# A change to a kernel

A Trainium2 kernel in Tile for eight cores. Each change is traced through the code before it is run; then its result is given, and at the end why.

## The inputs

From the reference program:

~~~python
D_MODEL = 1024
BATCH = 1
SEQ = 512
DEPTH = 1
PLE_DIM = 256
D_FF = 2816
GM_HEADS = 4
GM_HEAD_DIM = 128
GM_WIDTH = GM_HEADS * GM_HEAD_DIM
GM_CHUNK = 128
DN_HEADS = 4
DN_HEAD_DIM = 128
DN_WIDTH = DN_HEADS * DN_HEAD_DIM
DN_CHUNK = 64
N_DIR = 2
CONV_WIDTH = 5
MIX_WIDTH = GM_WIDTH + DN_WIDTH
EPS = 1e-6
SPLITS = (GM_WIDTH, 2 * GM_WIDTH, 2 * GM_WIDTH + 3 * DN_WIDTH, 2 * GM_WIDTH + 4 * DN_WIDTH,
          2 * GM_WIDTH + 4 * DN_WIDTH + N_DIR * DN_HEADS)
IN_COLS = 2 * GM_WIDTH + 4 * DN_WIDTH + 2 * N_DIR * DN_HEADS
kernel_name = 'hybrid_gmlp_gdn_macaron_encoder'
_drawn_inputs = setup_float32
def setup_float32(seed: int = 0) -> dict:
    key = jax.random.key(0)
    ks = jax.random.split(key, 32)
    f32 = jnp.float32
    L = DEPTH
    def nrm(i, shape, scale):
        return jax.random.normal(ks[i], shape, f32) * scale
    def gain(i, shape):
        return 1.0 + nrm(i, shape, 0.05)
    x = nrm(0, (BATCH, SEQ, D_MODEL), 1.0)
    p = nrm(1, (DEPTH, BATCH, SEQ, PLE_DIM), 1.0)
    a_log = jnp.log(jax.random.uniform(ks[13], (L, N_DIR, DN_HEADS), f32, 1.0, 16.0))
    dt = jnp.exp(jax.random.uniform(ks[14], (L, N_DIR, DN_HEADS), f32, math.log(1e-3), math.log(1e-1)))
    dt_bias = dt + jnp.log(-jnp.expm1(-dt))
    return {
        'x': x,
        'p': p,
        'ffn1_norm': gain(2, (L, D_MODEL)),
        'ffn1_w_gate': nrm(3, (L, D_MODEL, D_FF), D_MODEL ** -0.5),
        'ffn1_w_up': nrm(4, (L, D_MODEL, D_FF), D_MODEL ** -0.5),
        'ffn1_w_down': nrm(5, (L, D_FF, D_MODEL), D_FF ** -0.5),
        'mix_norm': gain(6, (L, D_MODEL)),
        'w_in': nrm(7, (L, D_MODEL, IN_COLS), D_MODEL ** -0.5),
        'gm_ln_g': gain(8, (L, GM_HEADS, GM_HEAD_DIM)),
        'gm_ln_b': nrm(9, (L, GM_HEADS, GM_HEAD_DIM), 0.02),
        'gm_ws': nrm(10, (L, GM_HEADS, GM_CHUNK, GM_CHUNK), GM_CHUNK ** -0.5),
        'gm_bs': 1.0 + nrm(11, (L, GM_HEADS, GM_CHUNK), 0.1),
        'dn_conv_w': nrm(12, (L, CONV_WIDTH, 3 * DN_WIDTH), CONV_WIDTH ** -0.5),
        'dn_a_log': a_log,
        'dn_dt_bias': dt_bias,
        'dn_out_norm': gain(15, (L, DN_HEAD_DIM)),
        'w_out': nrm(16, (L, MIX_WIDTH, D_MODEL), MIX_WIDTH ** -0.5),
        'ffn2_norm': gain(17, (L, D_MODEL)),
        'ffn2_w_gate': nrm(18, (L, D_MODEL, D_FF), D_MODEL ** -0.5),
        'ffn2_w_up': nrm(19, (L, D_MODEL, D_FF), D_MODEL ** -0.5),
        'ffn2_w_down': nrm(20, (L, D_FF, D_MODEL), D_FF ** -0.5),
        'ple_proj': nrm(21, (L, PLE_DIM, D_MODEL), PLE_DIM ** -0.5),
        'ple_norm': gain(22, (L, D_MODEL)),
        'ple_gate_norm': gain(23, (L, D_MODEL)),
        'ple_gate_w': nrm(24, (L, D_MODEL, D_MODEL), D_MODEL ** -0.5),
        'ple_gate_b': nrm(25, (L, D_MODEL), 0.02),
        'final_norm': gain(26, (D_MODEL,)),
    }
def setup_float32(seed=0):
    import zlib
    import numpy as np
    out = dict(_drawn_inputs(seed))
    spreads = {}
    factors = {'gm_ln_g': 3.47,
     'gm_ln_b': 8.0,
     'dn_out_norm': 3.674,
     'ffn2_norm': 3.811,
     'ple_norm': 10.168,
     'ple_gate_norm': 25.493,
     'ple_gate_b': 60.864}
    for name, (base, spread) in spreads.items():
        noise = np.random.default_rng([zlib.crc32(name.encode()), seed]).standard_normal(out[name].shape)
        drawn = base * np.exp(spread * noise) if base else spread * noise
        out[name] = __import__('jax').numpy.asarray(drawn.astype(out[name].dtype))
    for name, factor in factors.items():
        out[name] = (out[name] * factor).astype(out[name].dtype)
    return out
def setup_inputs():
    return {k: jnp.asarray(v).astype(jnp.bfloat16) for k, v in setup_float32(0).items()}
~~~

## The kernel

This version passes the check below. Parts that the changes do not touch are left out, as marked.

~~~python
import ml_dtypes
import numpy as np
import concourse.bass as bass
from concourse import mybir
AF = mybir.ActivationFunctionType
OP = mybir.AluOpType
BF = mybir.dt.bfloat16
F32 = mybir.dt.float32
I32 = mybir.dt.int32
GROUPS = [list(range(8))]
EPS = 1e-6
RB_MAGIC = 1597463007.0
def input_shard_spec():
    head = ("core_a", "core_b")
    every = ("core_a", "core_b", "hbm")
    return {
        "x": (None, every, None),
        "p": (None, None, every, None),
        "ffn1_w_gate": (None, None, every),
        "ffn1_w_up": (None, None, every),
        "ffn1_w_down": (None, every, None),
        "ffn2_w_gate": (None, None, every),
# ... lines 23 to 29 left out
def _tables():
# ... lines 31 to 34 left out
        before = (i[:, None] <= i[None, :]) if d == 0 else (i[:, None] >= i[None, :])
        strict = before & (i[:, None] != i[None, :])
        slots = [np.where(before, 0.0, -1e30), np.where(strict, 0.0, -1e30)]
        for hf in range(2):
            slots.append(before[hf * 64 + p64, :].astype(np.float64))
        for hf in range(2):
# ... lines 41 to 48 left out
        def compact(m):
            return np.concatenate([m[0:64, 0:64], m[64:128, 64:128]], axis=0)
# ... lines 51 to 59 left out
    bf = ml_dtypes.bfloat16
    return (np.stack(bts).astype(bf), np.stack(fts).astype(np.float32),
            np.eye(128).astype(bf), np.concatenate([np.eye(128, dtype=np.float32), sel], axis=1))
def kernel(tc, ins, outs):
    nc = tc.nc
    pid = nc.partition_id()
    head = pid // 2
    dirn = pid % 2
    tb_np, tf_np, id_np, cf_np = _tables()
    NB = tb_np.shape[2]
# ... lines 70 to 73 left out
    def after(dep, on):
        tc.add_manual_dep(
            dep.ins, on.ins.name,
            mybir.DependencyInfo(mybir.DependencyClass.Sync, mybir.DependencyReason.DATA),
            reason="order",
        )
    with tc.sbuf_pool(name="sb", bufs=1) as pool, tc.psum_pool(name="ps", bufs=8) as pp:
        cur = [pool]
        def T(name, shape, dt=BF, tag=None, bufs=None, pl=None):
            kw = {}
            if tag:
                kw = dict(tag=tag, bufs=bufs or 1)
            return (pl or cur[-1]).tile(shape, dt, name=name, **kw)
        def open_pool(name):
            cm = tc.tile_pool(name=name, bufs=1, reuse_waits="tile")
            cur.append(cm.__enter__())
            return cm
        def close_pool(cm):
            cur.pop()
            cm.__exit__(None, None, None)
        def PS(name, dt=F32):
            return pp.tile([128, 512 if dt == F32 else 1024], dt, name=name, tag="bank")
        V, S, G, PE, SY = nc.vector, nc.scalar, nc.gpsimd, nc.tensor, nc.sync
        every0 = [T(f"every0_{i}", [128, 8, 4, 64]) for i in range(2)]
        every1 = [T(f"every1_{i}", [128, 8, 4, 64]) for i in range(2)]
        every2 = every0
        gall = T("gall", [128, 8, 1, 16])
        frall = T("frall", [128, 8, 1, 1], F32)
        PIECES = ((0, 4), (4, 2), (6, 2))
        rs1 = [T(f"rs1_{i}", [128, 8, n, 64]) for i, (_, n) in enumerate(PIECES)]
        rs2 = rs1
        yrecv = T("yrecv", [128, 8, 2, 64])
        shared = [*[t[:] for t in every0], *[t[:] for t in every1], gall[:], frall[:], yrecv[:], *[t[:] for t in rs1]]
        with tc.collective(replica_groups=GROUPS, shared_outs=shared, sems=17) as cc, \
                tc.manual_schedule(engines={mybir.EngineType.Activation, mybir.EngineType.PE, mybir.EngineType.DVE, mybir.EngineType.Pool}):
            sem = iter(cc.sems)
            def gather(out, inp):
                s = next(sem)
                inc = cc.remote_dma_broadcast_einops(out, inp, remote_sem=s, repeat="R p a b -> S p R a b")
                cc.wait_inc(s, inc, acquire=[out])
            def alltoall(out, inp):
                s = next(sem)
                inc = cc.remote_dma_broadcast_einops(out, inp, remote_sem=s, rearrange="R p S a b -> S p R a b")
                cc.wait_inc(s, inc, acquire=[out])
            xown = T("xown", [64, 1024])
            SY.dma_start(out=xown[:], in_=ins["x"][0])
# ... lines 120 to 125 left out
            p1pool = cur[-1]
            w1g, w1u, w1d = T("w1g", [128, 8, 352]), T("w1u", [128, 8, 352]), T("w1d", [128, 3, 1024])
            cur.append(pool)
            SY.dma_start(out=w1g[:], in_=ins["ffn1_w_gate"][0].rearrange("(k p) c -> p k c", p=128))
            w1u_src = ins["ffn1_w_up"][0].rearrange("(k p) c -> p k c", p=128)
            SY.dma_start(out=w1u[:, 0:4, :], in_=w1u_src[:, 0:4, :])
            def load_ffn(g_, u_, d_, which):
                r = []
                if g_ is not None:
                    r.append(SY.dma_start(out=g_[:], in_=ins[f"ffn{which}_w_gate"][0].rearrange("(k p) c -> p k c", p=128)))
                if which == 1:
                    r.append(SY.dma_start(out=u_[:, 4:8, :], in_=w1u_src[:, 4:8, :]))
                else:
                    r.append(SY.dma_start(out=u_[:], in_=ins[f"ffn{which}_w_up"][0].rearrange("(k p) c -> p k c", p=128)))
                wd = ins[f"ffn{which}_w_down"][0]
                r.append(SY.dma_start(out=d_[:, 0:2, :], in_=wd[0:256, :].rearrange("(k p) c -> p k c", p=128)))
                r.append(SY.dma_start(out=d_[0:96, 2, :], in_=wd[256:352, :]))
                return r
            ones = T("ones", [128, 128])
            V.memset(ones[:], 1.0)
# ... lines 146 to 155 left out
            LNEXP, EXPTANH, SILU, GELU = "natural_log_exp_and_others", "exp_and_others", "silu_and_others", "gelu_apprx_tanh_and_others"
            table = S.preload_act_table_set
            def newton(v, n, name, iters=2):
# ... lines 159 to 164 left out
                for it in range(iters):
                    t = T(f"{name}_t{it}", [128, n], F32)
                    yn = T(f"{name}_y{it + 1}", [128, n], F32)
                    if n == 1:
                        V.tensor_scalar(t[:], y, y, hv[:], OP.mult, OP.mult)
                        V.tensor_scalar(yn[:], t[:], 1.5, y, OP.add, OP.mult)
                    else:
                        V.tensor_tensor(t[:], y, y, OP.mult)
                        V.scalar_tensor_tensor(t[:], t[:], -0.5, v, OP.mult, OP.mult)
                        V.scalar_tensor_tensor(yn[:], t[:], 1.5, y, OP.add, OP.mult)
                    y = yn[:]
                return y
            def rsqrt_act(src, n, scale, name):
                l = T(name + "_l", [128, n], F32)
                S.activation(l[:], src, AF.Ln, bias=epst[:], scale=scale)
                y = T(name + "_y", [128, n], F32)
                S.activation(y[:], l[:], AF.Exp, scale=-0.5)
                return y[:]
            def norm_T(parts, gcol, tag, out, before=None, wait=None, dest=None, hooks=(None, None)):
                sq = T("sq" + tag, [128, 8, 64])
                hg = T("hg" + tag, [128, 8, 64], F32)
                pn = PS("pn" + tag)
                def sums(d0, n):
                    for k in range(d0, d0 + n):
                        PE.matmul(pn[:, 0:64], ones[:], sq[:, k, :], start=k == 0, stop=k == 7)
                for i, (hp, d0, n) in enumerate(parts):
                    if before:
                        before(i)
                    if i == 1:
                        sums(*parts[0][1:])
                        if before:
                            before(2)
                    S.activation(sq[:, d0:d0 + n, :].rearrange("p k t -> p (k t)"), hp, AF.Square)
                    V.tensor_tensor(hg[:, d0:d0 + n, :], hp.rearrange("p (k t) -> p k t", k=n),
                                    gcol[:, d0:d0 + n].unsqueeze(2).to_broadcast([128, n, 64]), OP.mult)
                    if i == 0 and hooks[0]:
                        hooks[0]()
                sums(*parts[1][1:])
                if wait:
                    wait()
                y = rsqrt_act(pn[:, 0:64], 64, 1.0 / 1024, "nn" + tag)
                if hooks[1]:
                    hooks[1]()
                G.tensor_tensor(out[:, 6:8, :], hg[:, 6:8, :], y.unsqueeze(1).to_broadcast([128, 2, 64]), OP.mult)
                r = V.tensor_tensor(out[:, 0:4, :], hg[:, 0:4, :], y.unsqueeze(1).to_broadcast([128, 4, 64]), OP.mult)
                if dest:
                    gather(dest[0][:], out[:, 0:4, :])
                V.tensor_tensor(out[:, 4:6, :], hg[:, 4:6, :], y.unsqueeze(1).to_broadcast([128, 2, 64]), OP.mult)
                if dest:
                    gather(dest[1][:], out[:, 4:8, :])
                return r
            def warm(rhs, n, tag):
                pwm = PS("warm" + tag)
                for i in range(n):
                    PE.matmul(pwm[:, 0:rhs.shape[-1]], ones[:], rhs, start=True, stop=True)
            def hilo(parts, tag):
                hi, lo = T("hi" + tag, [128, 512]), T("lo" + tag, [128, 512])
                for hp, d0, n in parts:
                    cs = slice(d0 * 64, (d0 + n) * 64)
                    S.activation(hi[:, cs], hp, AF.Copy)
                    V.tensor_tensor(lo[:, cs], hp, hi[:, cs], OP.subtract)
                return hi, lo
            table(LNEXP)
            warm(ones[:], 20, "i")
# ... lines 229 to 235 left out
            n0 = T("n0", [128, 8, 64])
            n0op = norm_T([(px[0][:, 0:256], 0, 4), (px[1][:, 0:256], 4, 4)], col0[:], "x", n0, dest=every0, wait=lambda: warm(ones[:], 12, "j"))
            table(SILU)
            for dm in load_ffn(None, w1u, w1d, 1):
                after(dm, n0op)
            cols_r = T("cols_r", [40, 128])
# ... lines 242 to 245 left out
            for i in range(3):
                SY.dma_start(out=cols_r[25 + 5 * i:30 + 5 * i, :], in_=ins["dn_conv_w"][0, :, bass.ds(head * 128 + 512 * i, 128)])
            sc = T("sc", [128, 16])
            SY.dma_start(out=sc[:, 0:8], in_=ins["dn_a_log"][:, :, :].rearrange("o a b -> o (a b)").partition_broadcast(128).rearrange("p o d -> p (o d)"))
# ... lines 250 to 279 left out
            idc = T("idc", [128, 4, 64])
            def setup1(part):
                if part == 1:
                    for j in range(7, 15):
                        V.tensor_scalar(diag[:, j, :], ident, colv[:, 25 + j:26 + j], None, OP.mult)
                    return
                pc = PS("pc", BF)
                PE.transpose(pc[:, 0:40], cols_r[:], ident[0:40, 0:40])
                V.tensor_copy(colv[:], pc[:, 0:40])
                G.tensor_copy(idq[:], ident.unsqueeze(1).to_broadcast([128, 4, 128]))
                for hf in range(2):
                    hs = slice(hf * 64, (hf + 1) * 64)
                    G.tensor_copy(idc[hs, :, :], ident[hs, hs].unsqueeze(1).to_broadcast([64, 4, 64]))
                for j in range(7):
                    V.tensor_scalar(diag[:, j, :], ident, colv[:, 25 + j:26 + j], None, OP.mult)
# ... lines 295 to 299 left out
                V.tensor_scalar(hout[:], outn, 0.5, None, OP.mult)
            hout = T("hout", [128, 1], F32)
            FFW = ((0, 128), (128, 128), (256, 96))
            def merge_tail(wg, wu, eng, tag, pl):
                wm = T("wm" + tag, [128, 8, 192], pl=pl)
                for o, w_, a, n in ((0, wg, 256, 64), (128, wg, 320, 32), (64, wu, 256, 64), (160, wu, 320, 32)):
                    eng.tensor_copy(wm[:, :, o:o + n], w_[:, :, a:a + n])
                return wm
            def ffn(mov, wg, wu, wd, wm, dests, tag, mid=None):
                hT = T("hT" + tag, [128, 3, 512])
                SG = lambda i: T(f"sg{tag}{i}", [128, 512], F32, tag="sg", bufs=3, pl=pool)
                pgs = [PS(f"pg{tag}{f}") for f in range(2)]
                for kh in range(2):
                    for f in range(2):
                        for k in range(4 * kh, 4 * kh + 4):
                            PE.matmul(pgs[f][:], wg[:, k, f * 128:(f + 1) * 128], mov(k, 0, 8), start=k == 0, stop=k == 7)
                sgs = [SG(0), SG(1)]
                for f in range(2):
                    S.activation(sgs[f][:], pgs[f][:], AF.Silu)
                pA, pB, sA = PS("pA" + tag), PS("pB" + tag), SG(2)
                for k in range(8):
                    PE.matmul(pA[:], wm[:, k, 0:128], mov(k, 0, 8), start=k == 0, stop=k == 7)
                S.activation(sA[64:128, :], pA[0:64, :], AF.Silu)
                V.tensor_tensor(hT[0:64, 2, :], sA[64:128, :], pA[64:128, :], OP.mult)
                for k in range(8):
                    for hf in range(2):
                        PE.matmul(pB[hf * 64:(hf + 1) * 64, 0:256], wm[:, k, 128:192], mov(k, 4 * hf, 4 * hf + 4), start=k == 0, stop=k == 7)
# ... lines 327 to 332 left out
                for f in range(2):
# ... lines 334 to 336 left out
                    V.tensor_tensor(hT[:, f, :], sgs[f][:], pu[:], OP.mult)
                    if mid and f == 0:
                        mid(1)
                snds = [T(f"snd{tag}{piece}", [128, 8, n, 64], tag=f"snd{piece}", pl=pool) for piece, (_, n) in enumerate(PIECES)]
                pds = {}
                def down(dk, fs):
                    if dk not in pds:
                        pds[dk] = PS(f"pd{tag}{dk}")
                    if dk == 7:
                        pds[8] = PS(f"pd{tag}8")
                        for hf in range(2):
                            for f in fs:
                                m = FFW[f][1]
                                PE.matmul(pds[7 + hf][:, 0:256], wd[0:m, f, dk * 128:(dk + 1) * 128], hT[0:m, f, hf * 256:(hf + 1) * 256], start=f == 0, stop=f == 1)
                        return
                    for f in fs:
                        m = FFW[f][1]
                        PE.matmul(pds[dk][:], wd[0:m, f, dk * 128:(dk + 1) * 128], hT[0:m, f, :], start=f == 0, stop=f == 1)
                for dk in range(3):
                    down(dk, (0, 2))
                for piece, (d0, n) in enumerate(PIECES):
                    for q in range(n):
                        dk = d0 + q
                        down(dk, (1,) if dk < 3 else (0, 2, 1))
                        if dk == 7:
                            ev = S.activation(snds[piece][:, 0:4, q, :], pds[7][:, 0:256].rearrange("p (s t) -> p s t", s=4), AF.Copy)
                            V.tensor_copy(snds[piece][:, 4:8, q, :], pds[8][:, 0:256].rearrange("p (s t) -> p s t", s=4))
                            continue
                        src = pds[dk][:].rearrange("p (s t) -> p s t", s=8)
                        if q % 2:
                            ev = S.activation(snds[piece][:, :, q, :], src, AF.Copy)
                        else:
                            V.tensor_copy(snds[piece][:, :, q, :], src)
                    alltoall(dests[piece][:], snds[piece][:])
                return ev
            def reduce_piece(recv, prs, piece):
                d0, n = PIECES[piece]
                pr, o = prs[d0 // 4], (d0 % 4) * 64
                for r in range(8):
                    PE.matmul(pr[:, o:o + n * 64], halfid[:], recv[piece][:, r, :, :].rearrange("p a b -> p (a b)"),
                              start=False, stop=r == 7, skip_group_check=True)
            def reduce_norm(recv, prs, gcol, tag, out, wait, dest, hooks=(None, None)):
                parts = [(prs[0][:, 0:256], 0, 4), (prs[1][:, 0:256], 4, 4)]
                r = norm_T(parts, gcol, tag, out, lambda i: reduce_piece(recv, prs, i),
                           wait, dest, hooks)
                return parts, r
            cur.pop()
            wm1 = merge_tail(w1g, w1u, V, "1", p1pool)
            lastev = ffn(lambda k, a, b: every0[k // 4][:, a:b, k % 4, :], w1g, w1u, w1d, wm1, rs1, "a", setup1)
            close_pool(p1)
            plate = open_pool("plate")
            w2g, w2u, w2d = T("w2g", [128, 8, 352]), T("w2u", [128, 8, 352]), T("w2d", [128, 3, 1024])
            wout, plew, gw = T("wout", [128, 8, 1024]), T("plew", [128, 2, 1024]), T("gw", [128, 8, 1024])
            plen, fin = T("plen", [128, 512]), T("fin", [128, 512])
            gb_r = T("gb_r", [1, 1024])
            cur.append(pool)
            mids = []
            for j, off in ((3, 512), (4, 0)):
                mids.append(SY.dma_start(out=wz[:, j, :, :], in_=wi[:, :, bass.ds(head * 128 + off, 128)]))
            for dm in mids:
                after(dm, lastev)
            pr1 = [PS("pr1a"), PS("pr1b")]
            for dk in range(8):
# ... lines 400 to 402 left out
            n1 = T("n1", [128, 8, 64])
            h1p, n1op = reduce_norm(rs1, pr1, mixg, "m", n1, lambda: warm(n0[:].rearrange("p k t -> p (k t)"), 3, "sm"), every1)
            pab = PS("pab")
            for hf in range(2):
# ... lines 407 to 424 left out
            ghlop = V.tensor_tensor(ghl[64:128, 0, :], gv16[64:128, :], ghl[64:128, 0, :], OP.subtract)
            gather(gall[:], ghl[:])
            nmid = len(mids)
            mids.append(SY.dma_start(out=cf[:], in_=tabc[:, :]))
# ... lines 429 to 439 left out
            for hh in range(4):
                for k in range(8):
                    PE.matmul(pzg[:, hh * 64:(hh + 1) * 64], wzg[:, k, hh * 128:(hh + 1) * 128], n1[:, k, :], start=k == 0, stop=k == 7)
            S.activation(zg[:], pzg[:, 0:256], AF.Tanh, scale=0.5)
            warm(n1[:].rearrange("p k t -> p (k t)"), 1, "1")
            pm = open_pool("pm")
            pz = {}
            def zproj(j, ks):
                if j not in pz:
                    pz[j] = [PS(f"pz{j}a"), PS(f"pz{j}b")]
                for k in ks:
                    for hf in range(2):
                        PE.matmul(pz[j][hf][:, 0:256], wz[:, j, k, :], every1[k // 4][:, 4 * hf:4 * hf + 4, k % 4, :], start=k == 0, stop=k == 7)
            def zevac(j):
                r = V.tensor_copy(zp[j][:, 2:258], pz[j][0][:, 0:256])
                S.activation(zp[j][:, 258:514], pz[j][1][:, 0:256], AF.Copy)
                return r
            rows, pcv = [None] * 3, [None] * 3
            def conv(j, cs):
                if pcv[j] is None:
                    pcv[j] = PS(f"pcv{j}")
                grp = (1, 0, 2)[j]
                for c in cs:
                    for t in range(5):
                        PE.matmul(pcv[j][:, c * 128:(c + 1) * 128], zp[j][:, c * 128 + t:c * 128 + t + 128], diag[:, grp * 5 + t, :],
                                  start=t == 0, stop=t == 4)
            def silu2(j):
                rows[j] = T(f"rows{j}", [128, 4, 128])
                tw = T("tw", [128, 512], F32, tag="tw", bufs=2)
                S.activation(tw[:], pcv[j][:], AF.Tanh, scale=0.5)
                V.scalar_tensor_tensor(rows[j][:].rearrange("p c d -> p (c d)"), tw[:], 1.0, pcv[j][:], OP.add, OP.mult)
            def l2(r, nm):
                ss = l2_acts(r, nm)
                return l2_rest(r, nm, ss)
            def l2_acts(r, nm):
                jk = T("l2j" + nm, [128, 128], F32)
                ss = T("l2r" + nm, [128, 4], F32)
                for c in (2, 3):
                    S.activation(jk[:], r[:, c, :], AF.Square, accum_out=ss[:, c:c + 1])
                return ss
            def l2_rest(r, nm, ss):
                sq = T("l2s" + nm, [128, 2, 128], F32)
                V.tensor_tensor(sq[:], r[:, 0:2, :], r[:, 0:2, :], OP.mult)
                V.tensor_reduce(ss[:, 0:2], sq[:], mybir.AxisListType.X, OP.add)
                v = T("l2v" + nm, [128, 4], F32)
                V.tensor_scalar(ss[:], ss[:], 4 * EPS, None, OP.add)
                G.tensor_tensor(v[:], ss[:], nhalf[:], OP.pow)
                return v[:]
            def b4(col4):
                return col4.unsqueeze(2).to_broadcast([128, 4, 128])
            def scale4(out, in_, col4):
                for c in range(4):
                    V.tensor_scalar(out[:, c, :], in_[:, c, :], col4[:, c:c + 1], None, OP.mult)
            zproj(0, range(4))
            zproj(2, range(2))
            zproj(0, range(4, 8))
            n2h = T("n2h", [128, 8, 4, 64])
            col = dirn * 4 + head
            gs = T("gs", [128, 2, 8])
            V.tensor_copy(gs[:, 0, :].unsqueeze(2), gall[:, :, 0, bass.ds(col, 1)])
            V.tensor_copy(gs[:, 1, :].unsqueeze(2), gall[:, :, 0, bass.ds(col + 8, 1)])
            V.tensor_copy(n2h[:, 0:4].rearrange("p k s t -> p s k t"), every1[0][:, bass.ds(dirn * 4, 4), :, :])
            Mh = [tb[:, (2 + hf) * 128:(3 + hf) * 128] for hf in range(2)]
            Eh = [tb[:, (4 + hf) * 128:(5 + hf) * 128] for hf in range(2)]
            gb = T("gb", [128, 16, 128])
            G.tensor_copy(gb[:, 8:16, :], gs[:, 1, :].unsqueeze(2).to_broadcast([128, 8, 128]))
            pgc = PS("pgc")
            for hf in range(2):
                gh = gs[:, 0, :].rearrange("p (c h) -> p h c", h=2)[:, hf, :]
                bh = gs[:, 1, :].rearrange("p (c h) -> p h c", h=2)[:, hf, :]
                for slot, (lhs, rhs) in enumerate(((Mh[hf], gh), (ones[:], gh), (Eh[hf], bh))):
                    PE.matmul(pgc[:, slot * 4:slot * 4 + 4], lhs, rhs, start=hf == 0 and slot == 0, stop=hf == 1, skip_group_check=True)
            zev = zevac(0)
            V.tensor_copy(gb[:, 0:8, :], gs[:, 0, :].unsqueeze(2).to_broadcast([128, 8, 128]))
            E5 = T("E5", [128, 5, 4], F32)
            V.tensor_copy(E5[:, 0:3, :].rearrange("p a c -> p (a c)"), pgc[:, 0:12])
# ... lines 516 to 525 left out
            def decay(withb, slot, nm):
                pe = PS(nm)
                mask = tb[:, slot * 128:(slot + 1) * 128].unsqueeze(1).to_broadcast([128, 4, 128])
                PE.matmul(pe[:].rearrange("p (c m) -> p c m", c=4), ident, mask, start=True, stop=False, skip_group_check=True)
                for c in range(4):
                    o = pe[:, c * 128:(c + 1) * 128]
                    for hf in range(2):
                        PE.matmul(o, gb[:, 2 * c + hf, :], Mh[hf], start=False, stop=hf == 1 and not withb, skip_group_check=True)
                    if withb:
                        for hf in range(2):
                            PE.matmul(o, gb[:, 8 + 2 * c + hf, :], Eh[hf], start=False, stop=hf == 1, skip_group_check=True)
                return pe
            def dexp(dst, pe, cs):
                for c in cs:
                    S.activation(dst[:, c, :], pe[:, c * 128:(c + 1) * 128], AF.Exp, bias=ngc[:, c:c + 1])
# ... lines 541 to 547 left out
            kjk = T("kjk", [128, 128], F32)
            for c in (2, 3):
                S.activation(kjk[:], krow[:, c, :], AF.Square, accum_out=kss[:, c:c + 1])
            V.tensor_tensor(ksq[:], krow[:, 0:2, :], krow[:, 0:2, :], OP.mult)
            V.tensor_reduce(kss[:, 0:2], ksq[:], mybir.AxisListType.X, OP.add)
            dexp(DTb, pe2, (0,))
            kln, rkt = T("kln", [128, 4], F32), T("rkt", [128, 4], F32)
            S.activation(kln[:], kss[:], AF.Ln, bias=eps4[:])
            S.activation(rkt[:], kln[:], AF.Exp, scale=-0.5)
            rk = rkt[:]
            dexp(DTb, pe2, (1, 2, 3))
            zproj(1, range(8))
            V.tensor_copy(n2h[:, 4:8].rearrange("p k s t -> p s k t"), every1[1][:, bass.ds(dirn * 4, 4), :, :])
            dK, dQ, dE = T("dK", [128, 4, 128]), T("dQ", [128, 4, 128]), T("dE", [128, 4, 128])
            scale4(dK, idq, rk)
            nkb, kdc = T("nkb", [128, 4], F32), T("kdc", [128, 4], F32)
            for hf in range(2):
                V.tensor_copy(zp[1][:, 2 + 256 * hf:258 + 256 * hf], pz[1][hf][:, 0:256])
            V.scalar_tensor_tensor(nkb[:], rk, -1.0, beG, OP.mult, OP.mult)
            V.tensor_tensor(kdc[:], rk, ekd, OP.mult)
            DTc = T("DTc", [128, 4, 64])
            for hf in range(2):
                G.tensor_copy(DTc[hf * 64:(hf + 1) * 64, :, :], DTb[hf * 64:(hf + 1) * 64, :, hf * 64:(hf + 1) * 64])
            kd, R = T("kd", [128, 4, 128]), T("R", [128, 4, 256])
            G.tensor_tensor(kd[:], krow[:], b4(kdc[:]), OP.mult)
# ... lines 573 to 577 left out
            dexp(DT, pe1, (0, 1))
            S.activation(knT[:], pk[:], AF.Copy)
            dexp(DT, pe1, (2, 3))
            table(GELU)
# ... lines 582 to 587 left out
            def lev(l):
                return tb[:, 896 + l * 64:896 + (l + 1) * 64].unsqueeze(1).to_broadcast([128, 4, 64])
            D0 = T("D0", [128, 4, 64])
            V.scalar_tensor_tensor(D0[:], pdb[:, 512:768].rearrange("p (c m) -> p c m", c=4), -1.0, lev(6), OP.mult, OP.mult)
            pvs = []
            def f_pv(c):
                pvs.append(PS(f"pv{c}"))
                for k in range(8):
                    PE.matmul(pvs[c][:, 0:128], n2h[:, k, 2 * c:2 * c + 2, :].rearrange("p s t -> p (s t)"), wz[:, 3, k, :], start=k == 0, stop=k == 7)
            pkc = PS("pkc")
            for c in range(4):
# ... lines 599 to 619 left out
            QKT = T("QKT", [128, 4, 128])
# ... lines 621 to 625 left out
            def bank(nm):
                if nm not in banks:
                    banks[nm] = PS(nm)
                return banks[nm]
            tws = {}
            def f_tw(j):
                rows[j] = T(f"rows{j}", [128, 4, 128])
                tws[j] = T("tw", [128, 512], F32, tag="tw", bufs=2)
                S.activation(tws[j][:], pcv[j][:], AF.Tanh, scale=0.5)
            def f_rows(j):
                V.scalar_tensor_tensor(rows[j][:].rearrange("p c d -> p (c d)"), tws[j][:], 1.0, pcv[j][:], OP.add, OP.mult)
            def f_rv():
                G.tensor_tensor(R[:, :, 0:128], rows[2][:], b4(hbeta[:]), OP.mult)
            def f_gl():
                V.tensor_scalar(hbeta[:], beta, 0.5, None, OP.mult)
                V.tensor_scalar(gl12[:, 2:3], gl[:, 2:3], bcol, None, OP.mult)
                V.tensor_scalar(gl12[:, 3:4], gl[:, 1:2], bcol, None, OP.mult)
                V.scalar_tensor_tensor(gl12[:, 0:1], gl[:, 1:2], fcol, gl12[:, 2:3], OP.mult, OP.add)
                V.scalar_tensor_tensor(gl12[:, 1:2], gl[:, 2:3], fcol, gl12[:, 3:4], OP.mult, OP.add)
            hbeta, gl12 = T("hbeta", [128, 4], F32), T("gl12", [128, 4], F32)
            def f_gv(c):
                S.activation(gv[:, c * 128:(c + 1) * 128], pvs[c][:, 0:128], AF.Gelu_apprx_tanh)
            def f_pkk():
                for c in range(4):
                    cs = slice(c * 128, (c + 1) * 128)
                    PE.matmul(bank("pkk")[:, cs], knT[:, cs], knT[:, cs], start=True, stop=True)
            def f_d7():
                for c in range(4):
                    PE.transpose(pdb[:, c * 128:(c + 1) * 128], DT7[:, c, :], ident)
            def f_d7s():
                S.activation(D7[:].rearrange("p c m -> p (c m)"), pdb[:, 0:512], AF.Copy)
            def f_n7():
                V.scalar_tensor_tensor(N7[:], bank("pkk")[:].rearrange("p (c m) -> p c m", c=4), -1.0, D7[:], OP.mult, OP.mult)
            def f_stats(c):
                bst = T(f"bst{c}", [128, 6], F32)
                V.bn_stats(bst[:], gv[:, c * 128:(c + 1) * 128])
                V.bn_aggr(mv[:, c, :], bst[:])
            def f_lr():
                V.tensor_scalar(lr[:], mv[:, :, 1], EPS, None, OP.add)
                G.tensor_tensor(lr[:], lr[:], nhalf[:, 0:2], OP.pow)
            def f_ln_v():
                for c in range(2):
                    V.tensor_scalar(vt[:, c, :], gv[:, c * 128:(c + 1) * 128], mv[:, c, 0:1], lr[:, c:c + 1], OP.subtract, OP.mult)
            def f_ln_g():
                G.tensor_tensor(vt[:], vt[:], lng[:].unsqueeze(1).to_broadcast([128, 2, 128]), OP.mult)
                G.tensor_tensor(vln[:], vt[:], lnb_[:].unsqueeze(1).to_broadcast([128, 2, 128]), OP.add)
            def f_puu(ks):
                for k in ks:
                    PE.matmul(bank("puu")[:, 0:256], wz[:, 4, k, :], n2h[:, k, :, :], start=k == 0, stop=k == 7)
            def f_ws():
                pw = PS("pw", BF)
                PE.transpose(pw[:, 0:128], ws_r[:], ident)
                S.activation(wsT[:], pw[:, 0:128], AF.Copy)
            def f_kd():
                V.tensor_scalar(kdf[:], kd[:], fcol, None, OP.mult)
                V.tensor_scalar(kdb[:], kd[:], bcol, None, OP.mult)
            qs = {}
            def f_qa():
                jk = T("l2jq", [128, 128], F32)
                ss = qs["ss"] = T("l2rq", [128, 4], F32)
                for c in range(4):
                    S.activation(jk[:], rows[1][:, c, :], AF.Square, accum_out=ss[:, c:c + 1])
            def f_qb():
                ss, v = qs["ss"], T("l2vq", [128, 4], F32)
                V.tensor_scalar(ss[:], ss[:], 4 * EPS, None, OP.add)
                G.tensor_tensor(v[:], ss[:], nhalf[:], OP.pow)
                qs["rq"] = v[:]
            def f_qn():
                G.tensor_tensor(dQ[:], idq[:], b4(qs["rq"]), OP.mult)
                V.scalar_tensor_tensor(rqe[:], qs["rq"], 128.0 ** -0.5, eG, OP.mult, OP.mult)
            def zevac_v(j):
                for hf in range(2):
                    V.tensor_copy(zp[j][:, 2 + 256 * hf:258 + 256 * hf], pz[j][hf][:, 0:256])
            def f_dE():
                G.tensor_tensor(dE[:], idq[:], b4(rqe[:]), OP.mult)
            def f_pq():
                for c in range(4):
                    PE.matmul(bank("pq")[:, c * 128:(c + 1) * 128], rows[1][:, c, :], dQ[:, c, :], start=True, stop=True)
            def f_qnT():
                S.activation(qnT[:], bank("pq")[:], AF.Copy, scale=128.0 ** -0.5)
            def f_pqk():
                for c in range(4):
                    cs = slice(c * 128, (c + 1) * 128)
                    PE.matmul(bank("pqk")[:, cs], knT[:, cs], qnT[:, cs], start=True, stop=True)
            def f_qkt():
                V.tensor_tensor(QKT[:], bank("pqk")[:].rearrange("p (c m) -> p c m", c=4), DT[:], OP.mult)
            def z2(*ks):
                return lambda: zproj(2, ks)
            def call(f, *a):
                return lambda: f(*a)
# ... lines 716 to 725 left out
            CH = ((1, 2), (0, 3))
            hvs = [slice(hf * 64, (hf + 1) * 64) for hf in range(2)]
            XY = [XY1[:, :, 1:3, :], XY1[:, :, 0:4:3, :]]
            for l in range(2, 7):
                P = [None, None]
# ... lines 731 to 777 left out
            def f_sol(s_):
                for i in range(2):
                    PE.matmul(sol[s_][:, i * 256:(i + 1) * 256], ZTs[s_][:, i, :], tRs[s_][:, i, :], start=True, stop=True)
            def f_un(s_, j):
                S.activation(un[s_][:, :, j, :], sol[s_][:].rearrange("p (c j d) -> p c j d", c=2, j=2)[:, :, j, :], AF.Copy)
# ... lines 783 to 792 left out
            def uc(c):
                return un[where[c][0]][:, where[c][1], 0, :]
            def nwc(c):
                return un[where[c][0]][:, where[c][1], 1, :]
            S.activation(gu[:], bank("puu")[:, 0:256], AF.Gelu_apprx_tanh)
            AT = [T(f"AT{i}", [128, 128]) for i in range(2)]
# ... lines 799 to 807 left out
            QS = ((1, pQa, 0), (2, pQa, 1), (0, pQb, 0), (3, pQb, 1))
            def pq_mm(js):
                for j, (c, pQ, i) in enumerate(QS):
                    if j in js:
                        PE.matmul(pQ[:, i * 128:(i + 1) * 128], rows[1][:, c, :], dE[:, c, :], start=True, stop=False)
                        PE.matmul(pQ[:, i * 128:(i + 1) * 128], nwc(c), QKT[:, c, :], start=False, stop=True)
# ... lines 814 to 819 left out
            def step_a(nm, cf_, cb_):
                psts[nm] = PS(nm)
                PE.matmul(psts[nm][:, 0:128], kdf[:, cf_, :], uc(cf_), start=True, stop=False)
                PE.matmul(psts[nm][:, 0:128], kdb[:, cb_, :], uc(cb_), start=False, stop=False)
            def step_b(nm, i, s_in):
                PE.matmul(psts[nm][:, 0:128], AT[i][:], s_in[:], start=False, stop=True)
                so = T(nm + "s", [128, 128])
                S.activation(so[:], psts[nm][:, 0:128], AF.Copy)
                return so
# ... lines 829 to 839 left out
            OS = ((1, poi, 0), (2, poi, 1), (0, poo, 0), (3, poo, 1))
# ... lines 841 to 900 left out
            def wo(part, i):
                for dk in range(4 * i, 4 * i + 4):
                    for kt in range(4 * part, 4 * part + 4):
                        rhs = ygm[:, kt, :] if kt < 4 else ydn[:, kt - 4, :]
                        PE.matmul(ph[i][:, dk % 4 * 64:(dk % 4 + 1) * 64], wout[:, kt, dk * 128:(dk + 1) * 128], rhs,
                                  start=False, stop=kt == 7, skip_group_check=True)
# ... lines 907 to 909 left out
            php = [(ph[0][:, 0:256], 0, 4), (ph[1][:, 0:256], 4, 4)]
            norm_T(php, ffn2g, "f", n2, lambda i: wo(1, i) if i < 2 else None, dest=every2, wait=lambda: warm(h1hi[:], 4, "sf"))
            table(SILU)
            h2hi, h2lo = hilo(php, "2")
            warm(n2[:].rearrange("p k t -> p (k t)"), 6, "2")
            eh = T("eh", [128, 512], F32)
            ej, es = T("er_j", [128, 512], F32), T("er_s", [128, 1], F32)
            S.activation(ej[:], pe_[:], AF.Square, accum_out=es[:])
            def ple_norm(part):
                if part == 1:
                    return
                pes = PS("pes")
                PE.matmul(pes[:, 0:1], cf[:, 128:256], es[:], start=True, stop=True)
                ev, er = T("er_v", [128, 1], F32), T("er_y", [128, 1], F32)
                V.tensor_scalar(ev[:], pes[:, 0:1], 1.0 / 1024, EPS, OP.mult, OP.add)
                G.tensor_tensor(er[:], ev[:], nhalf[:, 0:1], OP.pow)
                V.tensor_scalar(eh[:], pe_[:], er[:], 0.5, OP.mult, OP.mult)
                G.tensor_tensor(eh[:], eh[:], plen[:], OP.mult)
            ffn(lambda k, a, b: every2[k // 4][:, a:b, k % 4, :], w2g, w2u, w2d, wm2, rs2, "b", ple_norm)
            pr2 = [PS("pr2a"), PS("pr2b")]
            for i in range(2):
                PE.matmul(pr2[i][:, 0:256], ident, h2hi[:, i * 256:(i + 1) * 256], start=True, stop=False, skip_group_check=True)
                PE.matmul(pr2[i][:, 0:256], ident, h2lo[:, i * 256:(i + 1) * 256], start=False, stop=False, skip_group_check=True)
            n3 = T("n3", [128, 8, 64])
            pgt, ph3 = [PS("pgta"), PS("pgtb")], [PS("ph3a"), PS("ph3b")]
            h3hi, h3lo = T("hi3", [128, 512]), T("lo3", [128, 512])
            pr3 = [pr2[0][:, 0:256], pr2[1][:, 0:256]]
            def hi3(hf):
                S.activation(h3hi[:, hf * 256:(hf + 1) * 256], pr3[hf], AF.Copy)
            def lo3(hf):
                cs = slice(hf * 256, (hf + 1) * 256)
                V.tensor_tensor(h3lo[:, cs], pr3[hf], h3hi[:, cs], OP.subtract)
            def hook0():
                hi3(0)
                lo3(0)
            def resid(hf, i):
                for q in (2 * i, 2 * i + 1):
                    for j, part in enumerate((h3hi, h3lo)):
                        dk = hf * 4 + q
                        PE.matmul(ph3[i][hf * 64:(hf + 1) * 64, q % 2 * 128:(q % 2 + 1) * 128], part[:, dk * 64:(dk + 1) * 64], ident, start=j == 0, stop=j == 1)
            def wait3():
                resid(0, 0)
                resid(0, 1)
                warm(h2hi[:], 2, "sp")
            reduce_norm(rs2, pr2, pleg, "p", n3, wait3, None, (hook0, lambda: hi3(1)))
            lo3(1)
            table(EXPTANH)
            def gate(i):
                for k in range(8):
                    for hf in range(2):
                        PE.matmul(pgt[i][hf * 64:(hf + 1) * 64, 0:256], n3[:, k, :], gw[:, k, hf * 512 + i * 256:hf * 512 + (i + 1) * 256], start=k == 0, stop=False)
                for hf in range(2):
                    PE.matmul(pgt[i][hf * 64:(hf + 1) * 64, 0:256], onerow[:, 0:64], gb_r[:, hf * 512 + i * 256:hf * 512 + (i + 1) * 256], start=False, stop=True)
            gate(0)
            resid(1, 0)
            gate(1)
            resid(1, 1)
            pfr = PS("pfr")
            fss = []
            for i in range(2):
                th, h4 = T(f"th{i}", [128, 256], F32), T(f"h4{i}", [128, 256], F32)
                fj, fs = T(f"fr_j{i}", [128, 256], F32), T(f"fr_s{i}", [128, 1], F32)
                S.activation(th[:], pgt[i][:, 0:256], AF.Tanh, scale=0.5)
                V.scalar_tensor_tensor(h4[:], th[:], 1.0, eh[:, i * 256:(i + 1) * 256], OP.add, OP.mult)
                V.tensor_tensor(h4[:], h4[:], ph3[i][:, 0:256], OP.add)
                fss.append((fj, h4, fs))
                fo = T(f"fo{i}", [128, 256])
                G.tensor_tensor(fo[:], h4[:], fin[:, i * 256:(i + 1) * 256], OP.mult) if i == 0 else V.tensor_tensor(fo[:], h4[:], fin[:, 256:512], OP.mult)
                gather(every1[i][:].rearrange("p r a b -> p r (a b)").unsqueeze(2), fo[:].unsqueeze(1))
            for i, (fj, h4, fs) in enumerate(fss):
                S.activation(fj[:], h4[:], AF.Square, accum_out=fs[:])
                PE.matmul(pfr[:, 0:1], cf[:, 128:256], fs[:], start=i == 0, stop=i == 1)
            fv, fr = T("fr_v", [128, 1], F32), T("fr_y", [128, 1, 1], F32)
            V.tensor_scalar(fv[:], pfr[:, 0:1], 1.0 / 1024, EPS, OP.mult, OP.add)
            G.tensor_tensor(fr[:, :, 0], fv[:], nhalf[:, 0:1], OP.pow)
            gather(frall[:], fr[:])
            for i in range(2):
                src = every1[i][:].rearrange("p r a b -> p r (a b)")
                fout = T(f"fout{i}", [128, 8, 256])
                for r in range(8):
                    if r < 5:
                        V.tensor_scalar(fout[:, r, :], src[:, r, :], frall[:, r, 0, :], None, OP.mult)
                    else:
                        S.activation(fout[:, r, :], src[:, r, :], AF.Copy, scale=frall[:, r, 0, :])
                for hf in range(2):
                    SY.dma_start(
                        out=outs[0][0].rearrange("(r t) d -> t r d", t=64)[:, :, hf * 512 + i * 256:hf * 512 + (i + 1) * 256],
                        in_=fout[hf * 64:(hf + 1) * 64, :, :])
            for dm in late:
                after(dm, zev)
            close_pool(pf)
            cur.pop()
            close_pool(plate)
~~~

## The check

Each version is built for the chip and then run in the instruction-level simulator with its race detector on. The run must end, and the outputs must be finite and agree with the reference within bounds. A version can fail by a data race, a semaphore race, a deadlock, NaN or inf, wrong values, a read of memory that it has not written, or a refusal by the build. The simulator fills memory that was never written with NaN and refuses most reads of bytes that still belong to an earlier tile. Tile gives a tile its slot at its first write; tiles of one tag take their slots in the order in which the code first writes them, while other ready work may be reordered; a deadlock over slots is found when the kernel is built. The race detector takes semaphore waits and drains, with what follows from them, as order. Queue order serves between TensorE's matmuls and transposes, except in the row-tile case below; on another engine it does not order a compute instruction's write after an earlier compute instruction's read, whatever the distance. It also counts as data races, when nothing orders them, two engines on one PSUM bank and 32-partition quadrant, reads included; two matmuls from different row tiles of one tiling mode into one bank and quadrant; and two Pool instructions in which different Q7 cores both read or both write the same 16 partitions, the cores being counted from each operand's start partition. A wait on an engine's compute instruction covers its earlier compute instructions. Most reads of SBUF or PSUM bytes last written under another tensor's name are refused, padding included.

## Change 1, to the kernel above

~~~diff
--- before.py
+++ after.py
@@ -94,8 +94,13 @@
         def PS(name, dt=F32):
             return pp.tile([128, 512 if dt == F32 else 1024], dt, name=name, tag="bank")
         V, S, G, PE, SY = nc.vector, nc.scalar, nc.gpsimd, nc.tensor, nc.sync
-        every0 = [T(f"every0_{i}", [128, 8, 4, 64]) for i in range(2)]
-        every1 = [T(f"every1_{i}", [128, 8, 4, 64]) for i in range(2)]
+        PARTS = ((0, 2), (2, 2), (4, 4))
+        every0 = [T(f"every0_{i}", [128, 8, n, 64]) for i, (_, n) in enumerate(PARTS)]
+        every1 = [T(f"every1_{i}", [128, 8, n, 64]) for i, (_, n) in enumerate(PARTS)]
+        gat0 = T("gat0", [128, 8, 4, 64])
+        def blk(every, k, a, b):
+            i = min(k // 2, 2)
+            return every[i][:, a:b, k - PARTS[i][0], :]
         every2 = every0
         gall = T("gall", [128, 8, 1, 16])
         frall = T("frall", [128, 8, 1, 1], F32)
@@ -103,8 +108,8 @@
         rs1 = [T(f"rs1_{i}", [128, 8, n, 64]) for i, (_, n) in enumerate(PIECES)]
         rs2 = rs1
         yrecv = T("yrecv", [128, 8, 2, 64])
-        shared = [*[t[:] for t in every0], *[t[:] for t in every1], gall[:], frall[:], yrecv[:], *[t[:] for t in rs1]]
-        with tc.collective(replica_groups=GROUPS, shared_outs=shared, sems=17) as cc, \
+        shared = [*[t[:] for t in every0], *[t[:] for t in every1], gall[:], frall[:], gat0[:], yrecv[:], *[t[:] for t in rs1]]
+        with tc.collective(replica_groups=GROUPS, shared_outs=shared, sems=20) as cc, \
                 tc.manual_schedule(engines={mybir.EngineType.Activation, mybir.EngineType.PE, mybir.EngineType.DVE, mybir.EngineType.Pool}):
             sem = iter(cc.sems)
             def gather(out, inp):
@@ -205,13 +210,18 @@
                 y = rsqrt_act(pn[:, 0:64], 64, 1.0 / 1024, "nn" + tag)
                 if hooks[1]:
                     hooks[1]()
-                G.tensor_tensor(out[:, 6:8, :], hg[:, 6:8, :], y.unsqueeze(1).to_broadcast([128, 2, 64]), OP.mult)
-                r = V.tensor_tensor(out[:, 0:4, :], hg[:, 0:4, :], y.unsqueeze(1).to_broadcast([128, 4, 64]), OP.mult)
+                def mul(e, a, b):
+                    return e.tensor_tensor(out[:, a:b, :], hg[:, a:b, :], y.unsqueeze(1).to_broadcast([128, b - a, 64]), OP.mult)
+                r = mul(V, 0, 2)
                 if dest:
-                    gather(dest[0][:], out[:, 0:4, :])
-                V.tensor_tensor(out[:, 4:6, :], hg[:, 4:6, :], y.unsqueeze(1).to_broadcast([128, 2, 64]), OP.mult)
+                    gather(dest[0][:], out[:, 0:2, :])
+                mul(G, 6, 8)
+                mul(V, 2, 4)
                 if dest:
-                    gather(dest[1][:], out[:, 4:8, :])
+                    gather(dest[1][:], out[:, 2:4, :])
+                mul(V, 4, 6)
+                if dest:
+                    gather(dest[2][:], out[:, 4:8, :])
                 return r
             def warm(rhs, n, tag):
                 pwm = PS("warm" + tag)
@@ -309,9 +319,9 @@
                 hT = T("hT" + tag, [128, 3, 512])
                 SG = lambda i: T(f"sg{tag}{i}", [128, 512], F32, tag="sg", bufs=3, pl=pool)
                 pgs = [PS(f"pg{tag}{f}") for f in range(2)]
-                for kh in range(2):
+                for d0, n in PARTS:
                     for f in range(2):
-                        for k in range(4 * kh, 4 * kh + 4):
+                        for k in range(d0, d0 + n):
                             PE.matmul(pgs[f][:], wg[:, k, f * 128:(f + 1) * 128], mov(k, 0, 8), start=k == 0, stop=k == 7)
                 sgs = [SG(0), SG(1)]
                 for f in range(2):
@@ -382,7 +392,7 @@
                 return parts, r
             cur.pop()
             wm1 = merge_tail(w1g, w1u, V, "1", p1pool)
-            lastev = ffn(lambda k, a, b: every0[k // 4][:, a:b, k % 4, :], w1g, w1u, w1d, wm1, rs1, "a", setup1)
+            lastev = ffn(lambda k, a, b: blk(every0, k, a, b), w1g, w1u, w1d, wm1, rs1, "a", setup1)
             close_pool(p1)
             plate = open_pool("plate")
             w2g, w2u, w2d = T("w2g", [128, 8, 352]), T("w2u", [128, 8, 352]), T("w2d", [128, 3, 1024])
@@ -449,7 +459,7 @@
                     pz[j] = [PS(f"pz{j}a"), PS(f"pz{j}b")]
                 for k in ks:
                     for hf in range(2):
-                        PE.matmul(pz[j][hf][:, 0:256], wz[:, j, k, :], every1[k // 4][:, 4 * hf:4 * hf + 4, k % 4, :], start=k == 0, stop=k == 7)
+                        PE.matmul(pz[j][hf][:, 0:256], wz[:, j, k, :], blk(every1, k, 4 * hf, 4 * hf + 4), start=k == 0, stop=k == 7)
             def zevac(j):
                 r = V.tensor_copy(zp[j][:, 2:258], pz[j][0][:, 0:256])
                 S.activation(zp[j][:, 258:514], pz[j][1][:, 0:256], AF.Copy)
@@ -498,7 +508,8 @@
             gs = T("gs", [128, 2, 8])
             V.tensor_copy(gs[:, 0, :].unsqueeze(2), gall[:, :, 0, bass.ds(col, 1)])
             V.tensor_copy(gs[:, 1, :].unsqueeze(2), gall[:, :, 0, bass.ds(col + 8, 1)])
-            V.tensor_copy(n2h[:, 0:4].rearrange("p k s t -> p s k t"), every1[0][:, bass.ds(dirn * 4, 4), :, :])
+            for i in range(2):
+                V.tensor_copy(n2h[:, 2 * i:2 * i + 2].rearrange("p k s t -> p s k t"), every1[i][:, bass.ds(dirn * 4, 4), :, :])
             Mh = [tb[:, (2 + hf) * 128:(3 + hf) * 128] for hf in range(2)]
             Eh = [tb[:, (4 + hf) * 128:(5 + hf) * 128] for hf in range(2)]
             gb = T("gb", [128, 16, 128])
@@ -557,7 +568,7 @@
             rk = rkt[:]
             dexp(DTb, pe2, (1, 2, 3))
             zproj(1, range(8))
-            V.tensor_copy(n2h[:, 4:8].rearrange("p k s t -> p s k t"), every1[1][:, bass.ds(dirn * 4, 4), :, :])
+            V.tensor_copy(n2h[:, 4:8].rearrange("p k s t -> p s k t"), every1[2][:, bass.ds(dirn * 4, 4), :, :])
             dK, dQ, dE = T("dK", [128, 4, 128]), T("dQ", [128, 4, 128]), T("dE", [128, 4, 128])
             scale4(dK, idq, rk)
             nkb, kdc = T("nkb", [128, 4], F32), T("kdc", [128, 4], F32)
@@ -925,7 +936,7 @@
                 G.tensor_tensor(er[:], ev[:], nhalf[:, 0:1], OP.pow)
                 V.tensor_scalar(eh[:], pe_[:], er[:], 0.5, OP.mult, OP.mult)
                 G.tensor_tensor(eh[:], eh[:], plen[:], OP.mult)
-            ffn(lambda k, a, b: every2[k // 4][:, a:b, k % 4, :], w2g, w2u, w2d, wm2, rs2, "b", ple_norm)
+            ffn(lambda k, a, b: blk(every2, k, a, b), w2g, w2u, w2d, wm2, rs2, "b", ple_norm)
             pr2 = [PS("pr2a"), PS("pr2b")]
             for i in range(2):
                 PE.matmul(pr2[i][:, 0:256], ident, h2hi[:, i * 256:(i + 1) * 256], start=True, stop=False, skip_group_check=True)
@@ -965,7 +976,7 @@
             gate(1)
             resid(1, 1)
             pfr = PS("pfr")
-            fss = []
+            fss, gat = [], (gat0, every1[2])
             for i in range(2):
                 th, h4 = T(f"th{i}", [128, 256], F32), T(f"h4{i}", [128, 256], F32)
                 fj, fs = T(f"fr_j{i}", [128, 256], F32), T(f"fr_s{i}", [128, 1], F32)
@@ -974,8 +985,8 @@
                 V.tensor_tensor(h4[:], h4[:], ph3[i][:, 0:256], OP.add)
                 fss.append((fj, h4, fs))
                 fo = T(f"fo{i}", [128, 256])
-                G.tensor_tensor(fo[:], h4[:], fin[:, i * 256:(i + 1) * 256], OP.mult) if i == 0 else V.tensor_tensor(fo[:], h4[:], fin[:, 256:512], OP.mult)
-                gather(every1[i][:].rearrange("p r a b -> p r (a b)").unsqueeze(2), fo[:].unsqueeze(1))
+                V.tensor_tensor(fo[:], h4[:], fin[:, i * 256:(i + 1) * 256], OP.mult)
+                gather(gat[i][:].rearrange("p r a b -> p r (a b)").unsqueeze(2), fo[:].unsqueeze(1))
             for i, (fj, h4, fs) in enumerate(fss):
                 S.activation(fj[:], h4[:], AF.Square, accum_out=fs[:])
                 PE.matmul(pfr[:, 0:1], cf[:, 128:256], fs[:], start=i == 0, stop=i == 1)
@@ -984,17 +995,21 @@
             G.tensor_tensor(fr[:, :, 0], fv[:], nhalf[:, 0:1], OP.pow)
             gather(frall[:], fr[:])
             for i in range(2):
-                src = every1[i][:].rearrange("p r a b -> p r (a b)")
-                fout = T(f"fout{i}", [128, 8, 256])
-                for r in range(8):
-                    if r < 5:
-                        V.tensor_scalar(fout[:, r, :], src[:, r, :], frall[:, r, 0, :], None, OP.mult)
-                    else:
-                        S.activation(fout[:, r, :], src[:, r, :], AF.Copy, scale=frall[:, r, 0, :])
-                for hf in range(2):
-                    SY.dma_start(
-                        out=outs[0][0].rearrange("(r t) d -> t r d", t=64)[:, :, hf * 512 + i * 256:hf * 512 + (i + 1) * 256],
-                        in_=fout[hf * 64:(hf + 1) * 64, :, :])
+                src = gat[i][:].rearrange("p r a b -> p r (a b)")
+                for q in range(2):
+                    fout = T(f"fout{i}{q}", [128, 4, 256])
+                    for r in range(4):
+                        row, scale = src[:, 4 * q + r, :], frall[:, 4 * q + r, 0, :]
+                        if r < (3, 2)[q]:
+                            V.tensor_scalar(fout[:, r, :], row, scale, None, OP.mult)
+                        elif q == 1 and r == 2:
+                            G.tensor_scalar(fout[:, r, :], row, scale, None, OP.mult)
+                        else:
+                            S.activation(fout[:, r, :], row, AF.Copy, scale=scale)
+                    for hf in range(2):
+                        SY.dma_start(
+                            out=outs[0][0].rearrange("(r t) d -> t r d", t=64)[:, 4 * q:4 * q + 4, hf * 512 + i * 256:hf * 512 + (i + 1) * 256],
+                            in_=fout[hf * 64:(hf + 1) * 64, :, :])
             for dm in late:
                 after(dm, zev)
             close_pool(pf)
~~~

### Trace

1. The diff, hunk by hunk.
 - Buffers: `every0` and `every1` go from two tiles of [128,8,4,64] to three with n = 2, 2, 4. `gat0` [128,8,4,64] and the helper `blk` are new.
 - `shared` gains `gat0[:]`, and `sems` goes from 17 to 20.
 - `norm_T`: four multiplies through `mul`, and three gathers in place of two. `r` is now the multiply of blocks 0:2, and the Pool multiply comes after the first gather.
 - `ffn`: the gate loop runs over `PARTS`. Both `ffn` calls and `zproj` index through `blk`.
 - `n2h`: blocks 0:4 are copied by two instructions, and blocks 4:8 come from `every1[2]`.
 - Final stage: receive buffers are `(gat0, every1[2])`, and both `fo` multiplies are on V.
 - Output: four `fout` tiles [128,4,256], one row of each q = 1 tile on Pool, and eight stores.

2. Semaphores. `gather` and `alltoall` each take one with `next(sem)`. Before: norms "x", "m", "f" take 2 each, which is 6; two ffns with 3 pieces take 6; `gall` 1, the final pair 2, `frall` 1. That is 16, and the remaining one fits `yrecv`, whose exchange is in an omitted part; 17 agrees with the constant. After: 9 + 6 + 1 + 2 + 1 + 1 = 20. Norm "p" passes `None` for `dest` and takes none. The iterator is exactly used up, and no semaphore serves two transfers, so increments of one exchange cannot meet the wait of another.

3. `blk`, by hand. k=0: i=0, index 0. k=1: i=0, index 1. k=2: i=1, index 2-2=0. k=3: i=1, index 1. k=4: i=min(2,2)=2, index 0. k=6: 6//2=3 is clamped to 2, index 2. k=7: index 3. Every index is below its tile's n, and `every[i][:, a:b, idx, :]` is [128, b-a, 64]. For `mov(k, 0, 8)` that is 512 moving columns; for `zproj` 4 × 64 = 256. Only the row step changes, from 256 to 128 elements in the small tiles, inside the partition.

4. What do the three gathers write? `dest[0]` receives `out[:, 0:2, :]`, blocks 0 and 1; `dest[1]` receives `out[:, 2:4, :]`; `dest[2]` receives `out[:, 4:8, :]`. Shapes are [128,2,64], [128,2,64] and [128,4,64] against [128,8,n,64]. This agrees with `PARTS` and with `blk`, so each k reads the block it names. All receive bytes of a tile are filled by its own gather: eight ranks times n blocks.

5. Is any block of `out` sent before it is written? Block ranges multiplied are 0:2 (V), 6:8 (G), 2:4 (V), 4:6 (V), which cover 0:8 once. Gather 0 follows 0:2; gather 1 follows 2:4; gather 2 follows both 6:8 and 4:6 in program order, so Tile sees both writers and adds waits. V writes and Pool writes fall in different columns of `out`, and both only read `hg` and `y`. With `dest` None all four multiplies still run, so `n3` is whole.

6. Could the moved Pool multiply make a cycle? In program order it stands after gather 0 and before gather 1. It needs `hg` and `y`, both produced earlier. Even if the send or wait of gather 0 held up Pool, gather 0 needs only the 0:2 product on every core, and no core's 0:2 product needs the Pool result. The dependence runs forward on all eight cores, which leaves no loop.

7. `n0op` is now the 0:2 multiply. It is used in `after(dm, n0op)` for the loads of `w1u[:, 4:8]`, `w1d`. These delay the loads; the consumers depend on the loads through tile tracking. An earlier anchor removes no data wait. `n1op` is used, if at all, in unprinted lines.

8. Gate loop. Trips: (0,2): f=0 k=0,1, f=1 k=0,1; (2,2): k=2,3 for each f; (4,4): k=4..7 for each f. Each f has its own bank `pgs[f]`. `start` is at k=0 and `stop` at k=7 once per bank, so interleaving the two groups never clears the other's bits: per the Trainium skill's PSUM page, a first matmul clears only the bank it writes. The sums match the earlier ones in order of k.

9. `n2h` copies. i=0: `n2h[:, 0:2]` viewed as [128,4,2,64] from `every1[0][:, ds(dirn*4,4), :, :]`, also [128,4,2,64]. i=1: `n2h[:, 2:4]` from `every1[1]`. Later `n2h[:, 4:8]` is [128,4,4,64] from `every1[2]`. All eight blocks are written before `f_pv` and `f_puu` use them.

10. Reuse by remote writes. `every2 = every0` gets its second gather at norm "f". Can a fast core overwrite blocks that a slow core still reads in ffn1? The sender's `h1p` sums need `rs1` pieces from every core. The slow core's sends need `hT`, and `hT` needs all its matmuls over `every0[0..2]`. The reads are therefore behind the wait in the chain. The three-way split leaves this chain in place.

11. `every1[2]` is rewritten at the end by the second `fo` gather. Its readers are `zproj` k=4..7 and the second `n2h` copy. The sender's `fo` needs `n3`, which needs `rs2` from every core, which follows each core's `ffn` "b". PE and V issue the earlier reads ahead of that, and their results feed `ydn`, `ygm` and `n2`. `gat0` has no earlier contents and one gather only, and it is in `shared`, so no older reader exists. Shapes: both give [128,8,256] after the rearrange, then [128,8,1,256]; `fo[:].unsqueeze(1)` is [128,1,256]. `every1[0]`, now n=2, is no longer used there.

12. `fo` for i=0 on V: `h4` is fp32, `fin[:, 0:256]` bf16, both [128,256], all in SBUF from partition 0. The tracked dependency on `h4` stays. `h4` is read later by S for the squares, and nothing rewrites it.

13. Output loop. q=0: r=0,1,2 on V, since r < 3; r=3 on S. q=1: r=0,1 on V, r=2 on G, r=3 on S. Source rows 4q+r run 0..7, each with `frall[:, 4q+r, 0, :]`, [128,1] fp32. All four rows of each `fout` are written before the stores. Stores take [64,4,256] to rows r = 4q..4q+3 and columns hf*512+i*256, width 256; eight stores tile 512 × 1024 without overlap.

14. Is `G.tensor_scalar` legal? Its tensor input, pointer scalar and output are in SBUF, so the ban on Pool in PSUM does not touch it. The operation is one multiply with a per-partition scalar. The Trainium skill does not spell out this instruction for Pool, but names elementwise work as possible though slower there. All operands start at partition 0, so each Q7 core stays on its own 16 partitions. Pool reads `frall` and `gat[i]`, which the `acquire` of each `wait_inc` covers for any reader.

15. Space. The splits keep their totals: 2+2+4 = 4+4 blocks. `fout` is 4 × 2048 B against 2 × 4096 B. Only `gat0` adds 8·4·64·2 = 4096 B per partition. The total cannot be formed, since many tiles are in omitted lines.

16. Forecast. No printed line carries a fault. The riskiest new access is the final gather into `every1[2]`, closed by the data chain through `alltoall(dests[piece][:], snds[piece][:])` in ffn "b". What stays open is the unseen headroom for 4 KiB, and the Pool `tensor_scalar`, where a refusal by the build would come first. A pass is the likelier result.

Verdict before the run: it passes the check (chance of passing: 82 in 100).

### Result

The version passed the check.

## Why change 1 passed

A near version failed with a data race:

~~~text
concourse.bass_interp.WorkerRaceCondition: Worker process crashed during simulation: 1 (exit code 1), 2 (exit code 1), 3 (exit code 1), 4 (exit code 1), 6 (exit code 1), 7 (exit code 1), 8 (exit code 1)
Worker 1 raised bass_rust.RaceCondition: Multi-core race on rs1_0_115: prior op issued by core 5, current op issued by core 5 (detected on core 0)
WRITE(rs1_0_115) without proper synchronization with prior op WRITE(rs1_0_115) that updates collective_14_88 to 8, but this WRITE only waited on collective_14_88 >= 0.
[cut]
~~~

From that version to this one:

~~~diff
--- before.py
+++ after.py
@@ -98,4 +98,5 @@
         every0 = [T(f"every0_{i}", [128, 8, n, 64]) for i, (_, n) in enumerate(PARTS)]
         every1 = [T(f"every1_{i}", [128, 8, n, 64]) for i, (_, n) in enumerate(PARTS)]
+        gat0 = T("gat0", [128, 8, 4, 64])
         def blk(every, k, a, b):
             i = min(k // 2, 2)
@@ -108,5 +109,5 @@
         rs2 = rs1
         yrecv = T("yrecv", [128, 8, 2, 64])
-        shared = [*[t[:] for t in every0], *[t[:] for t in every1], gall[:], frall[:], yrecv[:], *[t[:] for t in rs1]]
+        shared = [*[t[:] for t in every0], *[t[:] for t in every1], gall[:], frall[:], gat0[:], yrecv[:], *[t[:] for t in rs1]]
         with tc.collective(replica_groups=GROUPS, shared_outs=shared, sems=20) as cc, \
                 tc.manual_schedule(engines={mybir.EngineType.Activation, mybir.EngineType.PE, mybir.EngineType.DVE, mybir.EngineType.Pool}):
@@ -976,5 +977,5 @@
             resid(1, 1)
             pfr = PS("pfr")
-            fss, gat = [], (rs1[0], every1[2])
+            fss, gat = [], (gat0, every1[2])
             for i in range(2):
                 th, h4 = T(f"th{i}", [128, 256], F32), T(f"h4{i}", [128, 256], F32)
~~~

The weakest place is the first final gather, `gather(gat[i][:]...)` with i = 0, because it is a remote write into every peer. The near version pointed it at `rs1[0]`. Its message names two writes to `rs1_0` by core 5, detected on core 0: the earlier raises `collective_14`, while the later waited only for >= 0. `collective_14` fits piece 0 of ffn "b", whose destination `rs2[0]` is `rs1[0]`: counting sems from 0, norm "x" takes 0-2, ffn "a" 3-5, norm "m" 6-8, `gall` 9, `yrecv` 10 (its exchange is left out), norm "f" 11-13, ffn "b" 14-16.

By default `cc.wait_inc` holds no engine: it makes this core's later reads and writes of its own `acquire` buffer wait for the count. Core 5's wait shows that the peers' pieces reached core 5, not that its own piece reached core 0. Norm "p" has `dest` None, so no later exchange before `fo` carries that news.

`gat0 = T("gat0", [128, 8, 4, 64])`, listed in `shared`, has no earlier remote write, so no earlier push into it needs to be ordered before this one. `every1[2]` is safe for another reason. Each peer reads it in `zproj` after its count, and later sends its ffn "b" pieces. The sender's `n3`, and so its `fo`, needs those pieces.

On a chip. No chip run of this version is shown, and a pass in the simulator leaves that open.

The trace in hindsight. Step 11 decided it: "`gat0` has no earlier contents and one gather only", and the `every1[2]` chain through ffn "b" holds. It argued about older readers and did not ask whether a sender's own previous write had landed at the peer, which is what the near run broke on.

Step 11 is loose in one count: "the second `n2h` copy" is the second printed statement, but the loop runs two copies before it, so the one from `every1[2]` is the third that runs.

Step 2's 20 rests on one left-out `yrecv` exchange, and step 10 on left-out `ffn` lines. The pass settles for this checker the two doubts of step 16: space for 4096 B more and `G.tensor_scalar`.

To carry over. When a remote push is redirected into a buffer that an earlier exchange filled, check that something received from each peer after it consumed the earlier data precedes the new push; the sender's own receive wait does not show that its earlier push landed.
